# A change to a kernel

A Trainium2 kernel in raw Bass. Each change is traced through the code before it is run; then its result is given, and at the end why.

## The inputs

From the reference program:

~~~python
D_MODEL = 1024
BATCH = 1
SEQ = 256
DEPTH = 2
PLE_DIM = 256
N_MIXERS = 2
D_FF = 2816
FFN_HALF = 0.5
MLA_HEADS = 16
MLA_Q_RANK = 512
MLA_KV_RANK = 256
MLA_NOPE = 64
MLA_ROPE = 32
MLA_V = 64
ROPE_THETA = 10000.0
FOX_HEADS = 16
FOX_HEAD_DIM = 64
Q_BLOCK = 128
EPS = 1e-6
N_MLA_LAYERS = (DEPTH + N_MIXERS - 1) // N_MIXERS
N_FOX_LAYERS = DEPTH // N_MIXERS
DEPTH_2 = 1
BRANCH_W = D_MODEL // 2
POOL_WINDOWS = (2, 4, 8, 16)
N_POOL_GROUPS = len(POOL_WINDOWS)
POOL_GROUP_W = BRANCH_W // N_POOL_GROUPS
DILATED_GROUPS = ((128, 1), (512, 4), (2048, 16))
N_ATT_GROUPS = len(DILATED_GROUPS)
HEAD_DIM = 64
HEADS_PER_GROUP = BRANCH_W // HEAD_DIM
N_ATT_HEADS = N_ATT_GROUPS * HEADS_PER_GROUP
QKV_W = N_ATT_HEADS * HEAD_DIM
NUM_BUCKETS = 32
MAX_DISTANCE = 1024
IN_W = 2 * BRANCH_W + 3 * QKV_W + BRANCH_W + 2 * D_MODEL
RMS_EPS = 1e-6
NEG_INF = -1e30
_drawn_inputs = setup_inputs
def setup_inputs(seed=0):
    out = dict(first_inputs(seed))
    for name, value in second_inputs(seed + 1).items():
        if name != "x":
            out[name + "_2"] = value
    return out
def setup_inputs(seed=0):
    import zlib
    import numpy as np
    out = dict(_drawn_inputs(seed))
    spreads = {}
    factors = {'mla_g_q_lat': 3.292,
     'mla_g_qn': 3.404,
     'mla_g_kn': 3.43,
     'fox_g_qn': 3.068,
     'fox_g_kn': 2.706,
     'norm_gain_2': 3.971,
     'b_gate_2': 28.701,
     'rel_bias_2': 4.641,
     'pool_scale_2': 3.137}
    for name, (base, spread) in spreads.items():
        noise = np.random.default_rng([zlib.crc32(name.encode()), seed]).standard_normal(out[name].shape)
        drawn = base * np.exp(spread * noise) if base else spread * noise
        out[name] = __import__('jax').numpy.asarray(drawn.astype(out[name].dtype))
    for name, factor in factors.items():
        out[name] = (out[name] * factor).astype(out[name].dtype)
    return out
~~~

## The kernel

This version passes the check below. Parts that the changes do not touch are left out, as marked.

~~~python
from contextlib import ExitStack
import numpy as np
import concourse.bass as bass
from concourse import mybir
F32 = mybir.dt.float32
F32R = mybir.dt.float32r
BF16 = mybir.dt.bfloat16
I32 = mybir.dt.int32
ALU = mybir.AluOpType
ACT = mybir.ActivationFunctionType
AX = mybir.AxisListType.X
P = 128
S = 256
NT = S // P
D = 1024
DK = D // P
FF = 2816
FCH = FF // 256
PLE = 256
H = 16
QR, KVR, ROPE, NOPE = 512, 256, 32, 64
DQ = NOPE + ROPE
LAT = QR + KVR + ROPE
HD = 64
G3, H8 = 3, 8
NH2 = G3 * H8
EPS = 1e-6
RING = 4
GC = 2048
NEG = -1.0e30
DILATED = ((128, 1), (512, 4), (2048, 16))
POOL_WINDOWS = (2, 4, 8, 16)
G_LAYER, G_QLAT, G_KVLAT, G_NORM2, G_POOL = 32, 64, 68, 70, 78
NORM_GAIN = [0, 8, 16, 24, 32, 40, 48, 56, G_NORM2]
# ... lines 35 to 40 left out
RES, RUN = 4, 64
UNITS = [(0, n) for n in range(4)] + [(1, n) for n in range(2)] + [(2, n) for n in range(2)]
NU = len(UNITS)
U_FILLS = (2 * NU, 2 * NU, 2 * NU, NU)
U_FIRST = 6
WIN_IN = [16 * sum(8 if UNITS[j][0] == 0 else 4 for j in range(i % 2, i + 1, 2)) for i in range(NU)]
B2_COMBINE = U_FIRST + 2 * NU + 2
NRUN = 7 + 2
TAB = NRUN * 128
# ... lines 50 to 67 left out
    at = {}
    for name, kind in order:
        at[name] = (g, q, tuple(f), tuple(r))
# ... lines 71 to 75 left out
PLAN, NGROUPS = plan()
def heads_at():
    before = {"mla": (1, 1, 1, 0), "fox": (0, 0, 0, 3), "b2": (0, 0, 0, 2)}
    return {n: tuple([a + b for a, b in zip(PLAN[n][x], before[n])] for x in (2, 3)) for n in before}
HEADS = heads_at()
TABLE_AT = (2, 4, 6)
S_FILL = 10
OT_READS = tuple(HEADS["mla"][1][b] + H for b in range(4))
OT_FILLS = tuple(HEADS["mla"][0][b] + (H // 2, H // 2, H, H)[b] for b in range(4))
B2_END = tuple(HEADS["b2"][1][b] + U_FILLS[b] for b in range(4))
PAIRS = H // 2
FOX_CHUNKS = [0, 2, 4, 1, 3, 5]
FOX_TURN = {j + 3: j for j in range(PAIRS)}
FOX_AT = {(7, 0): 0, (8, 0): 1, (8, 1): 2, (10, 0): 3, (10, 1): 4, (12, 0): 5, (12, 1): 6}
FOX_REST = 7
FOX_BLOCKS = ((0, 0), (1, 1), (1, 0))
FOX_SPLITS = (8, 10, 12, 16)
def fox_fill(n):
    return n + (n > 0)
def fox_group(n):
    return 0 if n == 0 else 1 + 2 * n
def probs_at(j):
    return j + max(0, j - 1)
def turned_at(e):
    return min(e - 1, PAIRS) + e - 3
def build(nc, I, out):
    with ExitStack() as ctx:
        def sem(name):
            return ctx.enter_context(nc.semaphore(name))
        top = [0]
        def sb(name, shape, dt=F32):
            n = int(np.prod(shape[1:])) * (2 if dt == BF16 else 4)
            t = nc.alloc_sbuf_tensor_at(name, list(shape), dt, offset=BASE + top[0])
            top[0] += (n + 31) // 32 * 32
            return t
        BASE = (nc.sbuf_base + 63) // 64 * 64
# ... lines 112 to 143 left out
        XB = (BASE + top[0] + 127) // 128 * 128
        def region():
            at = [0]
            def x(name, shape, dt=F32, offset=None):
                n = int(np.prod(shape[1:])) * (2 if dt == BF16 else 4)
                o = at[0] if offset is None else offset
                at[0] = max(at[0], o + (n + 31) // 32 * 32)
                return nc.alloc_sbuf_tensor_at(name, list(shape), dt, offset=XB + o)
            return x
# ... lines 153 to 161 left out
        gate = x("gate", [P, NT, D])
# ... lines 163 to 241 left out
        acc_t = ctx.enter_context(nc.psum_tensor("acc", [P, NT, 2, 512], F32))
        M = ctx.enter_context(nc.psum_tensor("misc", [P, 4, 512], F32))
        scratch = nc.dram_tensor("bias_by_offset", (H8, NRUN, RUN, 128), F32, kind="Internal")
        compact = nc.dram_tensor("bias_table", (H8, TAB), F32, kind="Internal")
        decay_d = nc.dram_tensor("decay_rows", (NT, H, P), F32, kind="Internal")
        h_d = nc.dram_tensor("h_by_token", (S, D), F32, kind="Internal")
        def acc(q, t):
            return acc_t[:, t, q % 2, :]
# ... lines 250 to 267 left out
        m_read = [sem(f"m_read{i}") for i in range(4)]
# ... lines 269 to 272 left out
        xh_done = sem("xh_done")
# ... lines 274 to 312 left out
        def acc_reads(q):
            return 2 * (q // 2) + 2
        def tile_ready(eng, q, t, g, i=0, di=0):
            if t == 0 or g is None:
                eng.wait_ge(acc_ready, q + 1 + di * i)
            else:
                eng.wait_ge(w_used, g + 1 + 2 * di * i)
        def columns(g):
            gm, gx = PLAN["mla"][0], PLAN["fox"][0]
            if g in (gm, gm + 1):
                return 4 * (LAT - QR)
            if gm + 6 <= g < gm + 10:
                return 4 * 4 * DQ
            return DK * H if g == gx + 2 else GC
        block = ctx.enter_context(nc.Block())
        def copy_kv(eng, fill, t, n):
            src = acc(fill, t).rearrange("p (h d) -> p h d", d=NOPE + HD)
            dk = kn[:, t, :].rearrange("p (h d) -> p h d", d=DQ)[:, 4 * n:4 * n + 4, 0:NOPE]
            dv = vn[:, t, 4 * n * HD:4 * (n + 1) * HD].rearrange("p (h d) -> p h d", d=HD)
            for dst, part in ((dk, src[:, :, 0:NOPE]), (dv, src[:, :, NOPE:])):
                if eng is nc.scalar:
                    c = nc.scalar.activation(dst, part, ACT.Copy, scale=lrs[:, 1, t:t + 1])
                else:
                    c = nc.vector.tensor_scalar(dst, part, lrs[:, 1, t:t + 1], None, ALU.mult)
            c.then_inc(acc_read[fill % 2], 1)
        @block.sync
        def _(sp):
            def room(g, i=0):
                if g >= RING + 2:
                    sp.wait_ge(lo_done, g - RING - 1 + RING * i)
                elif g >= RING:
                    sp.wait_ge(piece_lo, 4 * (g - RING + 1))
            def fetch(g, parts, i=0):
                room(g, i)
                for dst, src in parts:
                    sp.dma_start(dst, src).then_inc(raw_in[g % RING], 16)
            def tall(g, w, row, col, n=512):
                dst = raw[:, g % RING, 0:4 * n].rearrange("p (k n) -> p k n", k=4)
                src = w[row:row + 512, col:col + n].rearrange("(k p) n -> p k n", p=P)
                fetch(g, [(dst[:, 2 * j:2 * j + 2, :], src[:, 2 * j:2 * j + 2, :]) for j in range(2)])
            def wide(g, w, row, col=0):
                dst = raw[:, g % RING, :].rearrange("p (k n) -> p k n", k=2)
                src = w[row:row + 256, col:col + D].rearrange("(k p) n -> p k n", p=P)
                fetch(g, [(dst[:, j:j + 1, :], src[:, j:j + 1, :]) for j in range(2)])
            def gate_up(g, w, k, c, i=0):
                dst = raw[:, g % RING, :].rearrange("p (k u n) -> p k u n", k=4, u=2)
                fetch(g, [(dst[:, :, j, :], w[512 * k:512 * k + 512, bass.ds(c * 256 + j * FF, 256)]
                           .rearrange("(k p) n -> p k n", p=P)) for j in range(2)], i)
# ... lines 361 to 380 left out
            def load_x(t):
                sp.dma_start(h[:, t, :], I["x"][0, t * P:(t + 1) * P, :]).then_inc(x_in[t], 16)
# ... lines 383 to 396 left out
            def ple(name, i):
                g = PLAN[name][0]
                for k in range(4):
                    wide(g + k, I["ple_w_gate"][i], 256 * k)
                wide(g + 4, I["ple_w_proj"][i], 0)
# ... lines 402 to 427 left out
            sp.wait_ge(y_out, 16 * 2 * NT)
        def rows_ready(eng, r, t):
            if r == 0:
                eng.wait_ge(x_in[t], 16)
            elif r in (4, 8):
                eng.wait_ge(h_added, NT * (r // 4 - 1) + t + 1)
            else:
                q = {1: PLAN["f0"][1] + 12, 2: PLAN["mla"][1] + 11 + H, 3: PLAN["f1"][1] + 12,
                     5: PLAN["f2"][1] + 12, 6: PLAN["fox"][1] + 8, 7: PLAN["f3"][1] + 12,
                     9: PLAN["b2"][1] + B2_OUT + 1}[r]
                eng.wait_ge(acc_read[q % 2], acc_reads(q) - 1 + t)
        def x_cols(x, r, k, t):
            if r == 8:
                x = zh if x is xh else zl
                return x[:, k, :].rearrange("p (a t j) -> p a t j", a=RES, t=NT)[:, :, t, :]
            return x[:, k, t * P:(t + 1) * P]
        def turned(r, k, t):
            m = M[:, 2 * t + k % 2, (k // 2) * P:(k // 2 + 1) * P]
            return m.rearrange("p (j a) -> p a j", a=RES) if r == 8 else m
        BY_FEATURES = [(t, k + j) for k in range(0, DK, 2) for t in range(NT) for j in range(2)]
        SMALL = 10
        FIRST_SILU = {"f0": 0, "f1": 1, "f2": 2, "f3": 3}
        OH = {"mla": 0, "fox": 4, "b2": 4 + PAIRS}
        @block.tensor
        def _(pe):
            warm = hn[:, 1, 0:320].bitcast(BF16)
            pe.wait_ge(warm_set, 1)
            for _ in range(9):
                pe.matmul(acc(1, 1), warm[:, 0:P], warm[:, P:P + 512], start=True, stop=True)
            def wait_group(g, i=0):
                pe.wait_ge(lo_done, g - 1 + RING * i)
            def open_acc(q, i=0):
                if q >= 2:
                    pe.wait_ge(acc_read[q % 2], acc_reads(q - 2) + 2 * i)
            def open_tile(q, t):
                if q >= 2:
                    pe.wait_ge(acc_read[q % 2], acc_reads(q - 2) - 1 + t)
            def open_m(b, reads):
                if reads:
                    pe.wait_ge(m_read[b], reads)
            def products(dst, hi, lo, rhs_h, rhs_l, first, last):
                pe.matmul(dst, hi, rhs_h, start=first, stop=False)
                pe.matmul(dst, hi, rhs_l, start=False, stop=False)
                return pe.matmul(dst, lo, rhs_h, start=False, stop=last)
            def tall_group(g, q, ah_, al_, k0, kts, n, first, last, x_wait=None):
                s = g % RING
                for k in range(kts):
# ... lines 475 to 477 left out
                    for t in range(NT):
                        mm = products(acc(q, t)[:, 0:n], ah_[:, k0 + k, t * P:(t + 1) * P],
                                      al_[:, k0 + k, t * P:(t + 1) * P],
                                      wh[:, s, k * n:(k + 1) * n], wl[:, s, k * n:(k + 1) * n],
                                      first and k == 0, last and k == kts - 1)
                        if last and t == 0 and k == kts - 1:
                            mm.then_inc(acc_ready, 1)
                mm.then_inc(w_used, 1)
            def wide_tile(g, q, t, ah_, al_, k0, first, last, between=None, x_wait=None):
                s = g % RING
                for k in range(2):
                    if x_wait:
                        x_wait(t, k0 + k)
                    if between and k == 1:
                        between()
                    xa = ah_[:, k0 + k, t * P:(t + 1) * P]
# ... lines 494 to 506 left out
            def wide_first(g, q, ah_, al_):
                s = g % RING
                for n in range(2):
                    for t in range(NT):
                        open_tile(q + n, t)
                        for k in range(2):
                            r = slice(k * D + n * 512, k * D + (n + 1) * 512)
                            cols = slice(t * P, (t + 1) * P)
                            mm = products(acc(q + n, t), ah_[:, k, cols], al_[:, k, cols], wh[:, s, r], wl[:, s, r],
                                          k == 0, False)
                mm.then_inc(w_used, 1)
            def wide_stage(g0, q, ah_, al_, kts, k_first=0, x_wait=None, between=None, tiled=False):
                if not tiled:
                    open_acc(q)
                    open_acc(q + 1)
                last = kts // 2 - 1
                for t in range(NT):
# ... lines 524 to 526 left out
                    for j in range(last + 1):
                        if t == 0:
                            wait_group(g0 + j)
                        wide_tile(g0 + j, q, t, ah_, al_, k_first + 2 * j, j == 0, j == last,
                                  between if t and j == last else None, x_wait)
            def turn(b, cols, src, rows=P, m=ident):
                return pe.transpose(M[0:rows, b, cols], src, m[:, :])
            def turn_rows(name, t, rows=h, opened=None):
                rd = opened or PLAN[name][3]
                for b in (2 * t, 2 * t + 1):
                    open_m(b, rd[b])
                for k in range(DK):
                    o = (k // 2) * P
                    mm = turn(2 * t + k % 2, slice(o, o + P), rows[:, t, k * P:(k + 1) * P])
                    if k >= DK - 2:
                        mm.then_inc(m_ready[2 * t + k % 2], 1)
            def turn_h(name, r):
                def work():
                    rows_ready(pe, r, 0)
                    turn_rows(name, 0)
                return work
            def x_wait(name):
                rd = PLAN[name][3]
                return lambda t, k: pe.wait_ge(m_read[2 * t + k % 2], rd[2 * t + k % 2] + k // 2 + 1)
            def first_fill(name, r, g, q, n=512):
                ready = x_wait(name)
                for t in range(NT):
                    open_tile(q, t)
                    for k in range(DK):
                        if t == 0 and g == 0:
                            pe.wait_ge(piece_lo, k + 1)
                        elif t == 0 and k % 4 == 0:
                            wait_group(g + k // 4)
                        if t == 0 and k == DK - 2:
                            rows_ready(pe, r, 1)
                            turn_rows(name, 1)
                        ready(t, k)
                        s, c = (g + k // 4) % RING, (k % 4) * n
                        mm = products(acc(q, t)[:, 0:n], xh[:, k, t * P:(t + 1) * P],
                                      xl[:, k, t * P:(t + 1) * P], wh[:, s, c:c + n], wl[:, s, c:c + n],
                                      k == 0, k == DK - 1)
                        if t == 0 and k == DK - 1:
                            mm.then_inc(acc_ready, 1)
                        if t == NT - 1 and k % 4 == 3:
                            mm.then_inc(w_used, 1)
            def ffn(name, nname, r, after, r_after, with_p=None):
                g0, q0, f0, r0 = PLAN[name]
                def chunk(c, i=0):
                    q, g = q0 + c, g0 + 2 * c
                    open_acc(q, i)
                    for k in range(2):
                        wait_group(g + k, i)
                        tall_group(g + k, q, xh, xl, 4 * k, 4, 512, k == 0, k == 1)
                        if k == 0:
                            turn_products(c - 1, i)
                def turn_products(c, i=0):
                    b, q = c % 2, q0 + c
                    pe.wait_ge(acc_read[q % 2], acc_reads(q) + 2 * i)
                    if r0[b] + c // 2 > 0:
                        pe.wait_ge(m_read[b], r0[b] + c // 2 + i)
                    for t in range(NT):
                        for k in range(2):
                            mm = turn(b, slice(k * S + t * P, k * S + (t + 1) * P),
                                      a_n[:, b, t, k * P:(k + 1) * P])
                    mm.then_inc(m_ready[b], 1)
                peel = 3 if g0 == 0 else 1
                first_fill(nname, r, g0, q0)
                for c in range(1, peel):
                    chunk(c)
                with pe.Fori(0, (FCH - peel) // 2) as i:
                    for c in range(2):
                        chunk(peel + c, i)
                q, g = q0 + FCH, g0 + 2 * FCH
                for c in range(FCH):
                    wait_group(g + c)
                    pe.wait_ge(m_read[c % 2], r0[c % 2] + c // 2 + 1)
# ... lines 603 to 672 left out
            def turn_o():
                pe.wait_ge(m_read[3], OT_READS[3])
                for t in range(NT):
                    turn_rows("mla", t, hn, OT_READS)
            def o_wait(t, k):
                pe.wait_ge(m_read[2 * t + k % 2], OT_READS[2 * t + k % 2] + 1)
# ... lines 679 to 684 left out
            def turn_latents(ks, fill):
                pe.wait_ge(acc_read[fill % 2], acc_reads(fill))
                for k in ks:
                    if k % 2 == 0:
                        open_m(k // 2, r[k // 2])
                    for t in range(NT):
                        o = (k % 2) * S + t * P
                        mm = turn(k // 2, slice(o, o + P), lat[:, t, k * P:(k + 1) * P])
                    if k % 2:
                        mm.then_inc(m_ready[k // 2], 1)
# ... lines 695 to 713 left out
            def mla_ready(i):
                if i % 8 == 0:
                    pe.wait_ge(q_rotated, i // 8 + 1)
                    pe.wait_ge(heads_ready, NT * (i // 8 + 1))
                    fill = q + 5
                    pe.wait_ge(acc_read[fill % 2], acc_reads(fill))
# ... lines 720 to 724 left out
            ffn("f1", "n2", 2, "n3", 3, with_p=0)
            def ple(name, nname, r, after, r_after):
                g, q, _, _ = PLAN[name]
                fr = PLAN["f1" if name == "p0" else "f3"][3][2]
                ready = x_wait(nname)
                def gate_wait(t, k):
                    if t == 0 and k == DK - 2:
                        rows_ready(pe, r, 1)
                        turn_rows(nname, 1)
                    ready(t, k)
# ... lines 735 to 784 left out
            def odd(i):
# ... lines 786 to 799 left out
                if 0 <= j < PAIRS:
                    for lane in range(2):
# ... lines 802 to 805 left out
                        mm.then_inc(m_ready[2 + lane], 1)
            def attend(at):
                if at in FOX_AT:
                    n = FOX_AT[at]
                    (odd if n % 2 else even)(n // 2)
# ... lines 811 to 888 left out
            def qkv_of(n, grp, t, head, w):
                return qkv[:, grp % 2, n, t, head * HD:head * HD + w]
# ... lines 891 to 948 left out
            def attend(w):
                i = (w - U_FIRST) // 2
                if 0 <= i <= NU:
                    (odd if (w - U_FIRST) % 2 else even)(i)
            def turn_fill(fill, rows):
                open_acc(fill)
                for k in range(4):
                    for t in range(NT):
                        o = (k % 2) * S + t * P
                        mm = pe.transpose(acc(fill, k // 2)[:, o:o + P], rows[:, t, k * P:(k + 1) * P], ident[:, :])
                mm.then_inc(acc_ready, 1)
# ... lines 960 to 1015 left out
            def turn_merged(t):
                pe.wait_ge(mg_done, t + 1)
                turn_rows("b2", t, mg, B2_END)
            wide_stage(g + 34, q + B2_PB, ybh, ybl, 4, 0,
                       lambda t, k: pe.wait_ge(acc_read[(q + B2_YBT) % 2], acc_reads(q + B2_YBT)) if t + k == 0
                       else None, lambda: turn_merged(0), True)
            def merged_wait(t, k):
                if t == 0 and k == 2:
                    turn_merged(1)
                pe.wait_ge(m_read[2 * t + k % 2], B2_END[2 * t + k % 2] + 1)
            wide_stage(g + 36, q + B2_OUT, zh, zl, DK, 0, merged_wait, None, True)
        @block.scalar
        def _(act):
            act.dma_start(ident[:, :], I["c_mats"][0]).then_inc(ident_in, 16)
            act.dma_start(gains[:, :], I["gains"]).then_inc(gains_in, 16)
            done = [2]
            def raw_at(g):
                return 32 * (g // RING + (g % RING >= 2))
            def piece(k):
                w = slice(512 * (k % 4), 512 * (k % 4) + 512)
                act.wait_ge(piece_in[k], 16)
                act.activation(wh[:, k // 4, w], raw[:, k // 4, w], ACT.Copy).then_inc(piece_hi, 1)
            def split(g, i=0):
                s, n = g % RING, columns(g)
                act.wait_ge(raw_in[s], raw_at(g) + 32 * i)
                if g >= RING:
                    act.wait_ge(w_used, g - RING + 1 + RING * i)
                act.activation(wh[:, s, 0:n], raw[:, s, 0:n], ACT.Copy).then_inc(hi_done, 1)
            def split_half(n):
                g = done[0]
                s, w = g % RING, slice(n * GC // 2, (n + 1) * GC // 2)
                act.wait_ge(raw_in[s], raw_at(g))
                act.wait_ge(w_used, g - RING + 1)
                e = act.activation(wh[:, s, w], raw[:, s, w], ACT.Copy)
                if n:
                    e.then_inc(hi_done, 1)
                    done[0] += 1
            def split_to(n):
                for g in range(done[0], min(n, NGROUPS)):
                    split(g)
                done[0] = max(done[0], min(n, NGROUPS))
            def squares(r, t):
                rows_ready(act, r, t)
                act.activation(hn[:, t, :], h[:, t, :], ACT.Square, accum_out=ssq[:, t:t + 1])\
                   .then_inc(sq_done, 1)
            def round_x(name, r, t, k):
                f, rd = PLAN[name][2:]
                b = 2 * t + k % 2
                if k < 2:
                    act.wait_ge(m_ready[b], f[b] + 1)
                else:
                    act.wait_ge(m_read[b], rd[b] + k // 2)
                c = NORM_GAIN[r] + k
                act.activation(x_cols(xh, r, k, t), turned(r, k, t), ACT.Copy,
                               scale=gains[:, c:c + 1]).then_inc(xh_done, 1)
            def norm(name, r, before=None, gate=False):
                for t in range(NT):
                    for k in range(DK):
                        if r + t == 0 and k != 1:
                            piece(max(k - 1, 0))
                        round_x(name, r, t, k)
                    if before and t + 1 < NT:
                        before(t + 1)
                    if not gate:
                        squares(r, t)
                        if t + 1 < NT and r:
                            split_to(done[0] + 1)
            def scaled(r, t):
                act.wait_ge(rstd_done, NT * r + t + 1)
                return rstd[:, t:t + 1]
            def ffn(name, r):
                g0, q0, f0, _ = PLAN[name]
                def silus(c, i=0):
                    q, g = q0 + c, g0 + 2 * c + 1
                    for t in range(NT):
                        tile_ready(act, q, t, g, i, 2)
                        if c == 0:
                            scaled(r, t)
                        act.activation(sg[:, c % 2, t, :], acc(q, t)[:, 0:256], ACT.Silu,
                                       scale=rstd[:, t:t + 1]).then_inc(silu_done, 1)
                def round_a(c, i=0):
                    b = c % 2
                    act.wait_ge(m_ready[b], f0[b] + c // 2 + 1 + i)
                    act.activation(ah[:, bass.ds(i * 4 + 2 * c, 2), :],
                                   M[:, b, :].rearrange("p (k n) -> p k n", k=2), ACT.Copy).then_inc(ah_done, 1)
                peel = 3 if g0 == 0 else 1
                for c in range(peel):
                    split_to(g0 + 2 * c + 3)
# ... lines 1104 to 1106 left out
                    silus(c)
                    if g0 == 0 and c == 1:
                        act.wait_ge(angles, 1)
                        act.activation(cs[:, :, :, :], rc[:, :, :, :], ACT.Sin).then_inc(sines, 1)
                with act.Fori(0, (FCH - peel) // 2) as i:
                    for c in range(peel, peel + 2):
                        split(g0 + 2 * c + 2, i)
                        round_a(c - 1, i)
                        split(g0 + 2 * c + 3, i)
                        silus(c, i)
                done[0] = g0 + 2 * FCH + 2
                split_to(g0 + 2 * FCH + 3)
                round_a(FCH - 1)
                if name in ("f1", "f3"):
                    act.wait_ge(m_ready[2], f0[2] + 1)
                    act.activation(ph[:, :, :], M[:, 2, :].rearrange("p (k n) -> p k n", k=2), ACT.Copy)\
                       .then_inc(ph_done, 1)
                split_to(g0 + 3 * FCH + 2)
            act.wait_ge(gains_in, 16)
            act.activation(rs[:, 0, 0:1], gains[:, 0:1], ACT.Copy)
            norm("n0", 0, lambda t: piece(DK - 1))
            ffn("f0", 0)
            norm("n1", 1)
            act.wait_ge(m_read[3], PLAN["n1"][3][3])
            act.dma_start(compact[:, :], tsb[:, :]).then_inc(table_out, 16)
            g, q, f, r = PLAN["mla"]
# ... lines 1133 to 1139 left out
            def round_latents(ks):
                for k in ks:
                    act.wait_ge(m_ready[k // 2], f[k // 2] + 1)
                    c = G_QLAT + k
                    act.activation(lh[:, k, :], M[:, k // 2, (k % 2) * S:(k % 2 + 1) * S], ACT.Copy,
                                   scale=gains[:, c:c + 1]).then_inc(lh_done, 1)
            split_to(g + 5)
            round_latents(range(4, 6))
# ... lines 1148 to 1174 left out
            def square_queries(c):
                w = slice(768 * c, 768 * c + 768)
                for t in range(NT):
                    for fill in (PLAN["mla"][1] + 6 + 2 * c, PLAN["mla"][1] + 7 + 2 * c):
                        act.wait_ge(acc_read[fill % 2], acc_reads(fill))
                    act.wait_ge(heads_ss, 2 * NT)
                    act.activation(sqb[:, t, w], qn[:, t, w], ACT.Square).then_inc(heads_sq, 1)
            for c in range(4):
# ... lines 1183 to 1185 left out
                act.activation(qn[:, 0, 384 * c:384 * c + 384], acc(fill, 0)[:, 0:384], ACT.Copy,
                               scale=lrs[:, 0, 0:1]).then_inc(acc_read[fill % 2], 1)
                if c == 1:
                    square_queries(0)
                split_to(g + 10 + c // 2)
            def heads():
                f, _ = HEADS["mla"]
                sq = PLAN["mla"][1] + S_FILL
                def step(i):
                    if i < H:
# ... lines 1196 to 1199 left out
                        act.activation(qkT[0:DQ, i % 2, 0:S], M[0:DQ, tb, 0:S], ACT.Copy,
                                       scale=headg[0:DQ, 0:1]).then_inc(m_read[tb], 1)
                    j = i - 1
                    if 0 <= j < H:
# ... lines 1204 to 1211 left out
            def round_rows(fills):
                for b in range(4):
                    act.wait_ge(m_ready[b], fills[b] + 1)
                    t = b // 2
                    act.activation(xh[:, b % 2::2, t * P:(t + 1) * P], M[:, b, :].rearrange("p (k n) -> p k n", k=4),
                                   ACT.Copy).then_inc(oh_done, 1)
# ... lines 1218 to 1227 left out
            ffn("f1", 2)
            def ple(name, nname, r, after, r_after):
                g, q, _, _ = PLAN[name]
                def sigmoids(t):
                    for n in range(2):
                        tile_ready(act, q + n, t, g + 3)
                        act.activation(gate[:, t, 512 * n:512 * n + 512], acc(q + n, t), ACT.Sigmoid,
                                       scale=scaled(r, t)).then_inc(acc_read[(q + n) % 2], 1)
                norm(nname, r, lambda t: split_to(g + 4), True)
                for t in range(NT):
# ... lines 1238 to 1254 left out
            def even(i):
                if i < PAIRS:
                    act.wait_ge(m_ready[0], hf[0] + 2 * i + 1)
                    act.activation(qTf[:, :], M[:, 0, 0:S], ACT.Copy, scale=headg[:, 2:3]).then_inc(m_read[0], 1)
                if i in FOX_TURN:
                    j = FOX_TURN[i]
                    act.wait_ge(m_ready[3], hf[3] + turned_at(i) + 1)
                    act.activation(oh[:, j, :], M[:, 3, 0:S], ACT.Copy).then_inc(oh_done, 1)
            def odd(i):
# ... lines 1264 to 1267 left out
                if i < PAIRS:
                    for lane in range(2):
# ... lines 1270 to 1274 left out
                        e.then_inc(fox_exp, 1)
            def attend(at):
                if at in FOX_AT:
                    n = FOX_AT[at]
                    (odd if n % 2 else even)(n // 2)
            for n, c in enumerate(FOX_CHUNKS):
                w, fill = fox_group(n), q + fox_fill(n)
                for k in range(2 if n else 0):
                    split_to(g + w + k + 3)
                    if n == 1 and k == 0:
                        act.wait_ge(m_read[3], r[3] + 1)
                        act.activation(fl[:, 1, :, :], fl[:, 0, :, :], ACT.Abs).then_inc(forget_exp, 1)
                        act.wait_ge(forget_exp, 1)
                        act.activation(fl[:, 1, :, :], fl[:, 1, :, :], ACT.Exp, scale=-1.0).then_inc(forget_exp, 1)
                        act.wait_ge(forget_exp, 2)
                        act.activation(fl[:, 1, :, :], fl[:, 1, :, :], ACT.Ln, bias=1.0).then_inc(forget_exp, 1)
                    for half in range(2):
                        attend((w + k, half))
                for t in range(NT):
# ... lines 1294 to 1296 left out
                    if c < 4:
# ... lines 1298 to 1300 left out
                        act.activation(sqf[:, m % 2, t, :], acc(fill, t), ACT.Square,
                                       scale=scaled(5, t)).then_inc(heads_sq, 1)
                    else:
                        act.activation(vf[:, t, 512 * (c - 4):512 * (c - 3)], acc(fill, t), ACT.Copy,
                                       scale=rstd[:, t:t + 1]).then_inc(acc_read[fill % 2], 1)
                    if n == 0:
                        if t == 0:
# ... lines 1308 to 1319 left out
            def even(i):
                if i < NU:
                    n = 256 if UNITS[i][0] == 0 else 512
                    act.wait_ge(m_ready[0], hf[0] + 2 * i + 1)
                    act.activation(qT2[:, 0:n], M[:, 0, 0:n], ACT.Copy, scale=HD ** -0.5).then_inc(m_read[0], 1)
                if i:
                    act.wait_ge(m_ready[3], hf[3] + i)
                    act.activation(pT2[:, 1, :], M[:, 3, :], ACT.Copy).then_inc(m_read[3], 1)
# ... lines 1328 to 1341 left out
            def attend(w):
                i = (w - U_FIRST) // 2
                if 0 <= i <= NU:
                    (odd if (w - U_FIRST) % 2 else even)(i)
            def scaledp(t):
                act.wait_ge(m_read[3], HEADS["b2"][1][3])
                return rstdp[:, t:t + 1]
            for c, (what, j) in enumerate(B2_CHUNKS):
                fill = q + B2_FILL[c]
                for k in range(2):
# ... lines 1352 to 1359 left out
                    if k == 1:
                        for t in range(NT):
                            if what in ("q", "v"):
                                tile_ready(act, fill, t, g + w)
                                act.activation(qkv[:, j % 2, 0 if what == "q" else 2, t, :], acc(fill, t),
                                               ACT.Copy, scale=scaledp(t)).then_inc(acc_read[fill % 2], 1)
                            elif what in ("a_gate", "b_gp"):
                                tile_ready(act, fill, t, g + w)
                                act.activation((s_a if what == "a_gate" else s_b)[:, t, :], acc(fill, t),
                                               ACT.Silu, scale=scaledp(t)).then_inc(acc_read[fill % 2], 1)
                            elif what == "g":
                                act.wait_ge(acc_read[fill % 2], acc_reads(fill) - 1 + t)
# ... lines 1372 to 1382 left out
                if c == 12:
                    pf = q + B2_YAT
                    for k in range(4):
                        act.wait_ge(acc_ready, pf + 1)
                        act.activation(yah[:, k, :], acc(pf, k // 2)[:, (k % 2) * S:(k % 2 + 1) * S], ACT.Copy,
                                       scale=gains[:, G_POOL + k:G_POOL + k + 1]).then_inc(oh_done, 1)
                if c == 14:
                    pf = q + B2_YBT
# ... lines 1391 to 1405 left out
        def _(dve):
            done = [2]
            steps = [0]
            def link(ins):
                steps[0] += 1
                ins.then_inc(v_step, 1)
                dve.wait_ge(v_step, steps[0])
            def piece(k):
                w = slice(512 * (k % 4), 512 * (k % 4) + 512)
                dve.wait_ge(piece_hi, k + 1)
                dve.tensor_tensor(wl[:, k // 4, w], raw[:, k // 4, w], wh[:, k // 4, w].bitcast(F32), ALU.subtract)\
                   .then_inc(piece_lo, 1)
            def split(g, i=0):
                s, n = g % RING, columns(g)
                dve.wait_ge(hi_done, g - 1 + RING * i)
                dve.tensor_tensor(wl[:, s, 0:n], raw[:, s, 0:n], wh[:, s, 0:n].bitcast(F32), ALU.subtract)\
                   .then_inc(lo_done, 1)
            def split_quarter(n):
                g = done[0]
                s, w = g % RING, slice(n * GC // 4, (n + 1) * GC // 4)
                dve.wait_ge(hi_done, g - 1)
                e = dve.tensor_tensor(wl[:, s, w], raw[:, s, w], wh[:, s, w].bitcast(F32), ALU.subtract)
                if n == 3:
                    e.then_inc(lo_done, 1)
                    done[0] += 1
            def split_half(n):
                g = done[0]
                s, w = g % RING, slice(n * GC // 2, (n + 1) * GC // 2)
                dve.wait_ge(hi_done, g - 1)
                e = dve.tensor_tensor(wl[:, s, w], raw[:, s, w], wh[:, s, w].bitcast(F32), ALU.subtract)
                if n:
                    e.then_inc(lo_done, 1)
                    done[0] += 1
            def split_to(n):
                for g in range(done[0], min(n, NGROUPS)):
                    split(g)
                done[0] = max(done[0], min(n, NGROUPS))
            def rest_x(name, r, t, k, n):
                dve.wait_ge(xh_done, NT * DK * r + n + 1)
                c = NORM_GAIN[r] + k
                dve.scalar_tensor_tensor(x_cols(xl, r, k, t), turned(r, k, t), gains[:, c:c + 1],
                                         x_cols(xh, r, k, t).bitcast(F32),
                                         ALU.mult, ALU.subtract).then_inc(m_read[2 * t + k % 2], 1)
            def rest(name, r, t):
                for k in range(DK):
                    if r + t == 0 and k != 1:
                        piece(max(k - 1, 0))
                    rest_x(name, r, t, k, DK * t + k)
            def scaled(r, t):
                dve.wait_ge(rstd_done, NT * r + t + 1)
                return rstd[:, t:t + 1]
            def pair(ap):
                return ap.rearrange("p (k n) -> p k n", k=2)
# ... lines 1459 to 1482 left out
            def head_constants():
# ... lines 1484 to 1486 left out
                dve.wait_ge(v_step, steps[0])
                for n, scale in enumerate((DQ ** -0.5, 1.0, -HD ** -0.5, 1.0)):
                    rows = HD if n < 2 else P
                    link(dve.tensor_scalar(headg[0:rows, n:n + 1], hraw[0:rows, n:n + 1], scale, None, ALU.mult))
                link(dve.tensor_copy(identb[:, :], ident[:, :]))
                link(dve.tensor_scalar(nidentb[:, :], ident[:, :], -1.0, None, ALU.mult))
                dve.memset(causal[:, 0:P], 0.0)
                link(dve.tensor_copy(causal[:, P:2 * P], causal_f[:, :]))
                link(dve.memset(rb[32:33, :], NEG))
            def rope_tables():
                dve.wait_ge(sines, 1)
                for n in range(2):
                    for t in range(NT):
                        for c, (half, fn) in enumerate(((0, 0), (1, 1), (0, 1), (1, 0))):
                            link(dve.tensor_tensor(tab[:, n, t, c, :], rgain[:, n, 16 * half:16 * half + 16],
                                                   cs[:, fn, t, :], ALU.mult))
                dve.tensor_copy(mxp[:, 0, :], posf[:, :]).then_inc(const_ready, 1)
            def residual(q, g, scale, t):
                for n in range(2):
                    tile_ready(dve, q + n, t, g)
                    part = h[:, t, 512 * n:512 * n + 512]
                    dve.scalar_tensor_tensor(part, acc(q + n, t), scale, part, ALU.mult, ALU.add)\
                       .then_inc(acc_read[(q + n) % 2], 1)
            def next_norm(name, r, q, g, scale, more=1):
                for t in range(NT):
                    residual(q, g, scale, t)
                    if t and more == 2:
                        split_to(done[0] + more)
                    rest(name, r, t)
                if more == 1:
                    split_to(done[0] + more)
            def ffn(name, r, after):
                g0, q0, f0, _ = PLAN[name]
                base = FIRST_SILU[name] * FCH
                def gated(c, i=0):
                    q = q0 + c
                    for t in range(NT):
                        dve.wait_ge(silu_done, NT * (base + c) + t + 1 + 4 * i)
                        dve.scalar_tensor_tensor(a_n[:, c % 2, t, :], acc(q, t)[:, 256:512], rstd[:, t:t + 1],
                                                 sg[:, c % 2, t, :], ALU.mult, ALU.mult)\
                           .then_inc(acc_read[q % 2], 1)
                def rest_a(c, i=0):
                    b = c % 2
                    dve.wait_ge(ah_done, base + c + 1 + 2 * i)
                    dve.tensor_tensor(al[:, bass.ds(i * 4 + 2 * c, 2), :], pair(M[:, b, :]),
                                      ah[:, bass.ds(i * 4 + 2 * c, 2), :].bitcast(F32), ALU.subtract)\
                       .then_inc(m_read[b], 1)
                peel = 3 if g0 == 0 else 1
                for c in range(peel):
# ... lines 1536 to 1540 left out
                    if g0 == 0:
                        (angles_reduced, head_constants, rope_tables)[c]()
                with dve.Fori(0, (FCH - peel) // 2) as i:
                    for c in range(peel, peel + 2):
                        split(g0 + 2 * c + 2, i)
                        rest_a(c - 1, i)
                        split(g0 + 2 * c + 3, i)
                        gated(c, i)
                done[0] = g0 + 2 * FCH + 2
                split_to(g0 + 2 * FCH + 3)
                rest_a(FCH - 1)
                if name in ("f1", "f3"):
                    dve.wait_ge(ph_done, 1 if name == "f1" else 2)
                    dve.tensor_tensor(pl[:, :, :], pair(M[:, 2, :]), ph[:, :, :].bitcast(F32), ALU.subtract)\
                       .then_inc(m_read[2], 1)
                if g0 == 0:
                    for j, c in enumerate(TABLE_AT):
                        split_to(g0 + 2 * FCH + c + 3)
                        dve.wait_ge(m_ready[3], f0[3] + j + 1)
                        w = 256 if j == 2 else 448
                        dve.tensor_copy(tsb[:, 448 * j:448 * j + w], M[0:H8, 3, 0:w]).then_inc(m_read[3], 1)
                split_to(g0 + 3 * FCH + 2)
                next_norm(after, r + 1, q0 + FCH, g0 + 3 * FCH - 1, 0.5, {"n1": 0, "n3": 2, "n7": 2}.get(after, 1))
            dve.memset(hn[:, 1, 0:320], 0.0).then_inc(warm_set, 1)
            dve.wait_ge(gains_in, 16)
            rest("n0", 0, 0)
            piece(DK - 1)
            rest("n0", 0, 1)
            ffn("f0", 0, "n1")
            g, q, f, r = PLAN["mla"]
            split_to(g + 4)
            for t in range(NT):
                dve.wait_ge(lat_sq, 2 * t + 2)
                dve.tensor_scalar(kpe[:, t, :], acc(q, t)[:, KVR:KVR + ROPE], scaled(1, t), None, ALU.mult)
                dve.tensor_scalar(lat[:, t, QR:QR + KVR], acc(q, t)[:, 0:KVR], rstd[:, t:t + 1], None,
                                  ALU.mult).then_inc(acc_read[q % 2], 1)
            def rest_latents(ks):
                for k in ks:
                    if k % 2 == 0:
                        dve.wait_ge(lh_done, (k - 4) % 6 + 2)
                    c = G_QLAT + k
                    e = dve.scalar_tensor_tensor(ll[:, k, :], M[:, k // 2, (k % 2) * S:(k % 2 + 1) * S],
                                                 gains[:, c:c + 1], lh[:, k, :].bitcast(F32),
                                                 ALU.mult, ALU.subtract)
                    if k % 2:
                        e.then_inc(m_read[k // 2], 1)
            def rotate(eng, x1, x2, table, tmp, ln):
                for n, (x, c) in enumerate(((x1, 0), (x2, 1), (x1, 2), (x2, 3))):
                    ln(eng.tensor_tensor(tmp[n], x, table[c], ALU.mult))
                ln(eng.tensor_tensor(x1, tmp[0], tmp[1], ALU.subtract))
                ln(eng.tensor_tensor(x2, tmp[2], tmp[3], ALU.add))
# ... lines 1592 to 1604 left out
            def sum_keys(c):
                for t in range(NT):
                    dve.wait_ge(heads_sq, NT * c + t + 1)
                    o = hss[:, 2 + t, 8 * c:8 * c + 8]
                    link(dve.tensor_reduce(o, heads3(sqb[:, t, 512 * c:512 * c + 512], NOPE), AX, ALU.add))
                    dve.tensor_scalar(o, o, kss[:, t:t + 1], None, ALU.add).then_inc(heads_ss, 1)
            def sum_queries(c):
                for t in range(NT):
                    dve.wait_ge(heads_sq, 2 * NT + NT * c + t + 1)
                    dve.tensor_reduce(hss[:, t, 8 * c:8 * c + 8],
                                      heads3(sqb[:, t, 768 * c:768 * c + 768], DQ),
                                      AX, ALU.add).then_inc(heads_ss, 1)
            def scale_keys(c):
                for t in range(NT):
                    dve.wait_ge(heads_rstd, NT * c + t + 1)
                    kv = heads3(kn[:, t, :], DQ)[:, 8 * c:8 * c + 8]
                    by = hrs[:, 2 + t, 8 * c:8 * c + 8].unsqueeze(2)
                    dve.tensor_tensor(kv[:, :, 0:NOPE], kv[:, :, 0:NOPE], by.to_broadcast([P, 8, NOPE]), ALU.mult)
                    dve.tensor_tensor(kv[:, :, NOPE:DQ], kpe[:, t, :].unsqueeze(1).to_broadcast([P, 8, ROPE]),
                                      by.to_broadcast([P, 8, ROPE]), ALU.mult).then_inc(heads_ready, 1)
# ... lines 1625 to 1647 left out
            def heads():
# ... lines 1649 to 1685 left out
                return step
            def rest_rows(done):
                for b in range(4):
                    t = b // 2
                    dve.wait_ge(oh_done, done + b + 1)
                    dve.tensor_tensor(xl[:, b % 2::2, t * P:(t + 1) * P],
                                      M[:, b, :].rearrange("p (k n) -> p k n", k=4),
                                      xh[:, b % 2::2, t * P:(t + 1) * P].bitcast(F32), ALU.subtract)\
                       .then_inc(m_read[b], 1)
            def matrix_out(g, q, r, nname):
                residual(q, g + 3, 1.0, 0)
                split_to(g + 6)
                rest(nname, r, 0)
                residual(q, g + 3, 1.0, 1)
                split_to(done[0] + 1)
                rest(nname, r, 1)
# ... lines 1702 to 1711 left out
            ffn("f1", 2, "n3")
            def ple(name, nname, r, after):
                g, q, _, _ = PLAN[name]
                def embed(t, n):
# ... lines 1716 to 1748 left out
            def sum_heads(m):
                for t in range(NT):
                    dve.wait_ge(heads_sq, 8 + 2 * m + t + 1)
                    dve.tensor_reduce(hss[:, t, 8 * (m % 2):8 * (m % 2) + 8], heads3(sqf[:, m % 2, t, :], HD),
                                      AX, ALU.add).then_inc(heads_ss, 1)
# ... lines 1754 to 1766 left out
            def part_at(n):
                if n - 1 in FOX_SPLITS:
                    split_half(0)
                    if n == FOX_SPLITS[-1] + 1:
                        split_half(1)
                elif n - 2 in FOX_SPLITS[:-1]:
                    split_half(1)
# ... lines 1774 to 1791 left out
            def odd(i):
# ... lines 1793 to 1814 left out
                part_at(2 * i + 1)
            def attend(at):
                if at in FOX_AT:
                    n = FOX_AT[at]
                    (odd if n % 2 else even)(n // 2)
# ... lines 1820 to 1859 left out
            def even(i):
                if i < NU:
                    n = 256 if UNITS[i][0] == 0 else 512
                    dve.wait_ge(m_ready[1], hf[1] + 2 * i + 1)
                    dve.tensor_copy(kT2[:, 0:n], M[:, 1, 0:n]).then_inc(m_read[1], 1)
                if i:
                    dve.wait_ge(m_ready[2], hf[2] + 2 * i - 1)
                    dve.tensor_copy(pT2[:, 0, :], M[:, 2, :]).then_inc(m_read[2], 1)
# ... lines 1868 to 1898 left out
            def attend(w):
                i = (w - U_FIRST) // 2
                if 0 <= i <= NU:
                    (odd if (w - U_FIRST) % 2 else even)(i)
            def scaledp(t):
                return rstdp[:, t:t + 1]
# ... lines 1905 to 2016 left out
            def link(ins):
                steps[0] += 1
                ins.then_inc(p_step, 1)
                pool.wait_ge(p_step, steps[0])
            def inverse_rms(dst, src, n, width, signal):
                link(pool.tensor_scalar(dst, src, 1.0 / width, EPS, ALU.mult, ALU.add))
                pool.tensor_tensor(dst, dst, mhalf[:, 0:n], ALU.pow).then_inc(signal, 1)
            def norm(r):
                for t in range(NT):
                    pool.wait_ge(sq_done, NT * r + t + 1)
                    inverse_rms(rstd[:, t:t + 1], ssq[:, t:t + 1], 1, D, rstd_done)
# ... lines 2028 to 2177 left out
    at = np.arange(S) % RES * RUN + np.arange(S) // RES
# ... lines 2179 to 2187 left out
_AS_IS = ["x", "p", "ffn1_w_in", "ffn1_w_out", "ffn2_w_in", "ffn2_w_out", "ple_w_proj", "ple_w_gate", "mla_w_in",
          "mla_w_uq", "mla_w_ukv", "mla_w_o", "fox_w_in", "fox_b_f", "fox_w_o", "w_in_2", "b_gate_2",
          "rel_bias_2", "w_pool_2", "w_proj_a_2", "w_proj_b_2", "w_out_2", "final_gain_2"]
_OUTS = [((1, S, D), "float32")]
def kernel(**inputs):
    import concourse.bacc as _bacc
    from concourse.bass_utils import run_bass_kernel_spmd as _run
    def per_feature(v):
        return np.asarray(v).reshape(-1, P).T
# ... lines 2197 to 2207 left out
    feed, I = {}, {}
    for name, a in arrays.items():
        feed[f"in_{name}_dram"] = a
        I[name] = nc.dram_tensor(f"in_{name}_dram", a.shape, mybir.dt.from_np(a.dtype), kind="ExternalInput").ap()
    out = nc.dram_tensor("out_0_dram", _OUTS[0][0], F32, kind="ExternalOutput").ap()
# ... lines 2213 to 2216 left out
~~~

## The check

Each version is built for the chip and then run in the instruction-level simulator with its race detector on. The run must end, and the outputs must be finite and agree with the reference within bounds. A version can fail by a data race, a semaphore race, a deadlock, NaN or inf, wrong values, a read of memory that it has not written, or a refusal by the build. The simulator fills memory that was never written with NaN and refuses most reads of bytes that still belong to an earlier tile.

## Change 1, to the kernel above

~~~diff
--- before.py
+++ after.py
@@ -1059,12 +1059,10 @@
                 act.activation(hn[:, t, :], h[:, t, :], ACT.Square, accum_out=ssq[:, t:t + 1])\
                    .then_inc(sq_done, 1)
             def round_x(name, r, t, k):
-                f, rd = PLAN[name][2:]
+                f = PLAN[name][2]
                 b = 2 * t + k % 2
                 if k < 2:
                     act.wait_ge(m_ready[b], f[b] + 1)
-                else:
-                    act.wait_ge(m_read[b], rd[b] + k // 2)
                 c = NORM_GAIN[r] + k
                 act.activation(x_cols(xh, r, k, t), turned(r, k, t), ACT.Copy,
                                scale=gains[:, c:c + 1]).then_inc(xh_done, 1)
~~~

### Trace

1. The diff has one hunk, in ACT's `round_x`. `f, rd = PLAN[name][2:]` becomes `f = PLAN[name][2]`, and the branch `else: act.wait_ge(m_read[b], rd[b] + k // 2)` goes. Touched: semaphores `m_read[0..3]`, banks `M[:, b, :]` with b = 2t + k%2, and the buffers `xh` (or `zh` at r = 8).

2. Name check. `PLAN` entries are `(g, q, tuple(f), tuple(r))`, so index 2 is the same `f`. `rd` has no other use in `round_x`, and no operand changes.

3. Could ACT now read a slice before PE writes it? `turn_rows` writes eight transposes for tile t, at offset (k//2)*128 of bank 2t + k%2. It raises `m_ready` only at k = 6 (bank 2t) and k = 7 (bank 2t+1). The kept wait at k = 0 covers slices 0, 2, 4, 6, and the one at k = 1 covers 1, 3, 5, 7. The Trainium skill's TensorE page says MATMULs complete in program order, so the increment follows all four slices. Data readiness holds for k = 2 to 7.

4. Could ACT overwrite `xh` while an older reader needs it? For k ≥ 2, ACT writes `xh[:, k, cols of t]` after `m_ready` for this tile. Earlier matmuls on those columns precede these transposes on PE, so they have finished. DVE's `rest_x` in the same norm reads slice k only, and each k is written once per tile. No overwrite appears in the printed lines.

5. Do the semaphore counts still hold? `m_read` is still raised once per `rest_x` by DVE, four per bank per norm, and PE's `x_wait` still uses `rd + k//2 + 1`. `xh_done` is still raised by ACT in k order, and DVE waits for `NT * DK * r + n + 1`. Only a waiter was removed, so no cycle is created and no count changes.

6. What did the removed wait order? At t = 0, k = 2: b = 0, threshold rd[0] + 1, reached when DVE's `rest_x` for k = 0 has read bank 0. At k = 4 it is rd[0] + 2, after k = 2; at k = 7, b = 1, threshold rd[1] + 3, after k = 5. So ACT entered a bank only once DVE had finished the previous slice of that bank. DVE entered slice k only after `xh_done` reported ACT's read of it. The two engines therefore alternated between the banks of a pair.

7. Is that order provided some other way now? ACT's trip is k = 0 (bank 0), k = 1 (bank 1), k = 2 (bank 0), with no wait on DVE after k = 1. DVE's k = 0 read needs only the first `xh_done`. ACT at k = 2 and DVE at k = 0 both read bank 0, all 128 partitions, at columns 128:256 and 0:128. Nothing orders ACT's k = 2 against the end of DVE's k = 0. The same holds at k = 4 against 0 or 2, and at k = 7 against 1, 3 or 5.
   In `norm("n0", 0, ...)` at t = 0, ACT's `piece(k - 1)` sits between rounds, but `piece` waits on `piece_in`, a DMA semaphore, and not on DVE. At t = 1 there are no pieces at all.

8. Does overlap harm when both sides only read? The Trainium skill's PSUM page states that ScalarE-read with VectorE-read on one bank × quadrant raises `PSUM_COLLISION`, disjoint columns included, and that colliding reads mostly return wrong data. Read against read thus counts as a bank conflict.

9. Can it occur in time? DVE can begin late: it runs `piece(0)` before its first `rest_x`, and in `next_norm` a residual precedes `rest` for each tile. ACT can then run up to seven slices ahead, with DVE's k = 0 beside ACT's k = 2 or 4. Even in step, DVE's PSUM cost of about (120 + 128)/0.96 = 258 ns against ACT's (172 + 128)/1.2 = 250 ns lets DVE drift behind. A lag of exactly one slice is not enforced by any semaphore.

10. Do other printed sites avoid this? `rest_latents` waits until ACT has read both halves of a bank, and `gated(t)` reads a bank after ACT's silu on it. These confirm the intended exclusion.

11. Weighing. Values, readiness and counts survive; the exclusion of ACT and DVE from one bank does not, from the first norm on. The remaining doubt is whether the detector reports read against read. The forecast is a PSUM bank conflict between ACT's `activation` at slice k and DVE's `scalar_tensor_tensor` at slice k - 2.

Verdict before the run: it fails with a data race (chance of passing: 17 in 100).

### Result

The version failed with a data race.

~~~text
PsumBankConflict: PSUM bank conflict (core 0): DVE READ(misc) and the earlier Activation READ(misc) both use PSUM bank 4, partitions 0-31, and nothing orders them: the earlier instruction is Activation instruction #8 and engine DVE is only synchronized with Activation instructions through #5.
Prior Instruction I-6557 : ACT Activation out=[dt.float32r@xh_54_set+512:[[2048, 128], [1, 128]]] in=[dt.float32@misc_set+128:[[2048, 128], [1, 128]], 0, dt.float32@gains_62_set+2:[[82, 128], [1, 1]], 0] func=ActivationFunctionType.Copy  update:S[xh_done]++1
Current Instruction I-8097 : DVE TensorScalarPtr wait:S[xh_done]>=1 out=[dt.float32r@xl_55_set:[[2048, 128], [1, 128]]] in=[dt.float32@misc_set:[[2048, 128], [1, 128]], dt.float32@gains_62_set:[[82, 128], [1, 1]], dt.float32@xh_54_set:[[2048, 128], [1, 128]]] op0=AluOpType.mult reverse0=False op1=AluOpType.subtract reverse1=False apply_transpose=False is_tensor_scalar_addr=False is_scalar_tensor_tensor=True is_tensor_tensor_scan=False negate_second_output=False  update:S[m_read0]++1
~~~

## Trying a fix

Step 7 found this fault. `misc_set+128` in Activation I-6557 is slice k = 2; `misc_set` in DVE I-8097, waiting `S[xh_done]>=1`, is slice k = 0. Both use PSUM bank 4, `M[:, 0, :]`; DVE is synchronized through Activation #5, and the conflicting read is #8.

~~~diff
--- before.py
+++ after.py
@@ -1064,4 +1064,6 @@
                 if k < 2:
                     act.wait_ge(m_ready[b], f[b] + 1)
+                elif r in (4, 8):
+                    act.wait_ge(m_read[b], PLAN[name][3][b] + k // 2)
                 c = NORM_GAIN[r] + k
                 act.activation(x_cols(xh, r, k, t), turned(r, k, t), ACT.Copy,
@@ -1440,5 +1442,6 @@
                 done[0] = max(done[0], min(n, NGROUPS))
             def rest_x(name, r, t, k, n):
-                dve.wait_ge(xh_done, NT * DK * r + n + 1)
+                last = n if r in (4, 8) else n + DK - 2 - k + k % 2
+                dve.wait_ge(xh_done, NT * DK * r + last + 1)
                 c = NORM_GAIN[r] + k
                 dve.scalar_tensor_tensor(x_cols(xl, r, k, t), turned(r, k, t), gains[:, c:c + 1],
~~~

For seven norms `rest_x` now waits for ACT's last read of its bank, count 7 or 8 of the tile, and ACT still waits on nothing from DVE. Norms 4 and 8, whose callers are left out and at least one of which likely follows `BY_FEATURES`, keep the alternation. ACT finishes a tile without DVE, so no cycle shows. The risk is a left-out caller in another order, or a left-out reader that relied on the removed wait; passing is likely. Chance of passing: 86 in 100.

The patched version passed the check.

The run confirms the patched version, though not on a chip. The words "ACT still waits on nothing from DVE" hold only inside `round_x`: between tiles `squares` still calls `rows_ready`, which from norm 1 on waits for counts that VectorE raises. For seven norms the patch cures the fault by ordering VectorE's reads of a bank after ScalarE's last one. It gives up VectorE's slice-by-slice following of ScalarE, and in norms 4 and 8 the change itself. Exempting those two rests on a guess at left-out callers, and neither hunk was run alone. No other printed place needs mending.

## Why change 1 failed

The deciding rule is that ScalarE and VectorE may not read one PSUM bank × quadrant unordered, disjoint columns included; the Trainium skill's PSUM page states it. Before the change, ScalarE's wait on `m_read[b]` supplied that order. The page measured such overlapping reads as raising `PSUM_COLLISION` with mostly wrong data, so a chip would be harmed whenever the two reads overlap (not run).

The trace in hindsight. The forecast of the failure was right, and by the real cause; steps 6 and 7 decided it, and step 8 supplied the rule. One aside in step 9 is false: the residual in `next_norm` cannot make VectorE late against ScalarE for its own tile, because `rows_ready` holds that tile's transposes, and so ScalarE's rounds, until the residual has raised `acc_read`. The verdict does not rest on it. The 258 and 250 ns in step 9 follow from the cost formulas but are estimates, which leave out the pointer scale's added cost; the finding does not need them. Step 11's doubt, whether the detector reports read against read, is settled: it does. No deciding step rested on left-out lines. The patched version passed, so no second fault was hidden behind the first in the seven norms; in norms 4 and 8 the removed wait is back, and the run does not show whether the change has another fault there. It shows that the order may also be supplied from VectorE's side, by a higher count of `xh_done`, where the order of the rounds is known.

To carry over. When a wait is removed between ScalarE and VectorE that take turns on one PSUM bank, check that another semaphore still orders every pair of their accesses in that bank × quadrant, reads of disjoint columns included; data readiness alone is not enough.
